# A change to a kernel

A Trainium2 kernel in raw Bass. Each change is traced through the code before it is run; then its result is given, and at the end why.

## The inputs

From the reference program:

~~~python
D_MODEL = 1024
BATCH = 1
SEQ = 1024
DEPTH = 1
DEC_BATCH = 1
DEC_SEQ = 64
PAST_LEN = 2048
CHUNK = 64
N_META = 16
EPS = 1e-6
D_POOL = D_MODEL // 2
POOL_WINDOWS = (2, 4, 8, 16)
N_POOL_GROUPS = len(POOL_WINDOWS)
POOL_GROUP_DIM = D_POOL // N_POOL_GROUPS
POOL_PAD = max(POOL_WINDOWS) - 1
GLA_HEADS = 4
GLA_DK = D_MODEL // 16
GLA_DV = D_MODEL // 8
D_QK = GLA_HEADS * GLA_DK
D_V = GLA_HEADS * GLA_DV
GATE_RANK = 16
GATE_TAU = 16.0
D_MIX = D_POOL + D_V
IN_SPLITS = (D_POOL, D_POOL + D_QK, D_POOL + 2 * D_QK, D_POOL + 2 * D_QK + D_V, D_POOL + 2 * D_QK + 2 * D_V)
D_IN = D_POOL + 2 * D_QK + 2 * D_V + GATE_RANK
N_GROUPS = 4
EXPERTS_PER_GROUP = 8
N_EXPERTS = N_GROUPS * EXPERTS_PER_GROUP
D_EXPERT = D_MODEL // 2
MOE_BLOCK = 128
kernel_name = 'hybrid_pool_gla_hiermoe_stream_step'
_drawn_inputs = setup_inputs
def setup_inputs(seed: int = 0) -> dict:
    key = jax.random.key(seed)
    ks = jax.random.split(key, 24)
    n = lambda i, shape: jax.random.normal(ks[i], shape, jnp.float32)
    return {
        'x_prompt': n(0, (BATCH, SEQ, D_MODEL)),
        'x_sample': n(1, (DEC_BATCH, DEC_SEQ, D_MODEL)),
        'state_pool': n(2, (DEPTH, DEC_BATCH, POOL_PAD, D_POOL)),
        'state_gla': n(3, (DEPTH, DEC_BATCH, GLA_HEADS, GLA_DK, GLA_DV)),
        'meta_tokens': n(4, (N_META, D_MODEL)),
        'norm_mix': 1.0 + 0.02 * n(5, (DEPTH, D_MODEL)),
        'w_in': n(6, (DEPTH, D_MODEL, D_IN)) * D_MODEL ** -0.5,
        'w_gate_up': n(7, (DEPTH, GATE_RANK, D_QK)) * GATE_RANK ** -0.5,
        'b_gate': 0.1 * n(8, (DEPTH, D_QK)),
        'w_pool': n(9, (DEPTH, N_POOL_GROUPS, POOL_GROUP_DIM, POOL_GROUP_DIM)) * POOL_GROUP_DIM ** -0.5,
        'pool_scale': 1.0 + 0.02 * n(10, (DEPTH, D_POOL)),
        'gla_norm': 1.0 + 0.02 * n(11, (DEPTH, D_V)),
        'w_out': n(12, (DEPTH, D_MIX, D_MODEL)) * D_MIX ** -0.5,
        'norm_ffn': 1.0 + 0.02 * n(13, (DEPTH, D_MODEL)),
        'w_router_group': n(14, (DEPTH, D_MODEL, N_GROUPS)) * D_MODEL ** -0.5,
        'b_router_group': 0.01 * n(15, (DEPTH, N_GROUPS)),
        'w_router_expert': n(16, (DEPTH, D_MODEL, N_EXPERTS)) * D_MODEL ** -0.5,
        'b_router_expert': 0.01 * n(17, (DEPTH, N_EXPERTS)),
        'w_expert_gate': n(18, (DEPTH, N_EXPERTS, D_MODEL, D_EXPERT)) * D_MODEL ** -0.5,
        'w_expert_up': n(19, (DEPTH, N_EXPERTS, D_MODEL, D_EXPERT)) * D_MODEL ** -0.5,
        'w_expert_down': n(20, (DEPTH, N_EXPERTS, D_EXPERT, D_MODEL)) * D_EXPERT ** -0.5,
        'norm_final': 1.0 + 0.02 * n(21, (D_MODEL,)),
    }
def setup_inputs(seed=0):
    import zlib
    import numpy as np
    out = dict(_drawn_inputs(seed))
    spreads = {}
    factors = {'gla_norm': 8.667,
     'b_router_group': 64.0,
     'b_router_expert': 5.051,
     'norm_final': 7.523,
     'pool_scale': 5.149,
     'norm_ffn': 2.994}
    for name, (base, spread) in spreads.items():
        noise = np.random.default_rng([zlib.crc32(name.encode()), seed]).standard_normal(out[name].shape)
        drawn = base * np.exp(spread * noise) if base else spread * noise
        out[name] = __import__('jax').numpy.asarray(drawn.astype(out[name].dtype))
    for name, factor in factors.items():
        out[name] = (out[name] * factor).astype(out[name].dtype)
    return out
~~~

## The kernel

This version passes the check below. Parts that the changes do not touch are left out, as marked.

~~~python
from contextlib import ExitStack
import concourse.bass as bass
from concourse import mybir
import numpy as np
F32 = mybir.dt.float32
BF16 = mybir.dt.bfloat16
I32 = mybir.dt.int32
ALU = mybir.AluOpType
ACT = mybir.ActivationFunctionType
AX = mybir.AxisListType
P = 128
D = 1024
KD = D // P
SEQ = 1024
SAMPLE = 64
CHUNK = 64
META = 16
PADS = CHUNK - META
TILES = (SAMPLE + PADS + META + SEQ) // P
EPS = 1e-6
D_POOL = D // 2
WINDOWS = (2, 4, 8, 16)
NG = len(WINDOWS)
HIST = max(WINDOWS) - 1
HEADS = 4
DK = D // 16
DV = D // 8
PAIRS = HEADS // 2
D_QK = HEADS * DK
D_V = HEADS * DV
RANK = 16
TAU = 16.0
D_IN = D_POOL + 2 * D_QK + 2 * D_V + RANK
U0, Q0, K0, V0, R0, Z0 = (0, D_POOL, D_POOL + D_QK, D_POOL + 2 * D_QK, D_POOL + 2 * D_QK + D_V, D_POOL + 2 * D_QK + 2 * D_V)
GROUPS = 4
PER_GROUP = 8
NE = GROUPS * PER_GROUP
FF = D // 2
KF = FF // P
NL = GROUPS + NE
BLOCK, STORE = 88, 96
TOKENS = SAMPLE + META + SEQ
PICKS = 2
EXTRA_PER_E = (TOKENS - 1) // BLOCK
EXTRA = (PICKS * TOKENS - 1) // BLOCK
PICK_ROWS = PICKS * TILES * P
EARLY_ROWS = PICK_ROWS - PICKS * P
OUT_ROWS = [SAMPLE] + [P] * (TILES - 1)
NO_ROW = 4096
QUEUES = 16
def gather_engine(slot):
    return 8 * (slot // 64) + slot // 4 % 8
def store_engine(slot):
    return slot * QUEUES // STORE
def slots_by_rank():
    load, free, order = [0] * QUEUES, list(range(BLOCK)), []
    while free:
        best = min(free, key=lambda j: (max(load[gather_engine(j)], load[store_engine(j)]), load[gather_engine(j)] + load[store_engine(j)], -j))
        load[gather_engine(best)] += 1
        load[store_engine(best)] += 1
        free.remove(best)
        order.append(best)
    return order
BIG = 3.0e38
SUMS_BUSY = 7
PE_TILES = {1: (0, 1), 3: (4, 5), 5: (6, 7), 7: (0, 1)}
PE_ORDER = sorted(PE_TILES)
DVE_ORDER = [i for i in range(TILES) if i not in PE_TILES]
START_BUSY, ROWS_BUSY = 54, 44
TG = 32
TG_AT = [(a, min(a + TG, BLOCK)) for a in range(0, BLOCK, TG)]
OWN = 3 * D // 8
REST = D // 4
REST_AT = [(6, 0), (7, 0), (6, REST)]
assert BLOCK <= STORE == P - TG == len(TG_AT) * TG and 2 * OWN + REST == D
_WIDTHS = [("ident", P), ("keep", PAIRS * P), ("causal", P), ("before", P), ("count_fix", NG * META),
           ("iota_block", STORE), ("iota_e", NE), ("first_g", GROUPS), ("first_e", PER_GROUP), ("pick", PICKS),
           ("valid", 1), ("block_edge", EXTRA_PER_E), ("iota_x", EXTRA), ("edge_x", EXTRA)]
COL = {}
# ... lines 80 to 83 left out
N_CONST = _at
def constants():
# ... lines 86 to 88 left out
    def put(name, v):
        c[:, COL[name][0]:COL[name][1]] = v
# ... lines 91 to 104 left out
    return c
def wait_parted(eng, sem, value, parted):
    eng.wait_ge(sem, value)
    if not isinstance(value, int):
        eng.sem_inc(parted, 1)
class Steps:
    def __init__(self, eng, sem):
        self.eng, self.sem, self.per, self.n, self.base = eng, sem, None, 0, 0
    def begin(self, i):
        self.n = 0
        self.base = i * self.per if self.per is not None else 0
    def __call__(self, ins):
        ins.then_inc(self.sem, 1)
        self.n += 1
    def settle(self):
        self.eng.wait_ge(self.sem, self.base + self.n)
    def then(self, ins):
        self(ins)
        self.settle()
    def end(self):
        assert self.per in (None, self.n)
        self.per = self.n
def build(nc, x_all, state_pool, state_gla, norm_mix, w_in, w_gate_up, b_gate, w_pool, pool_scale, gla_norm, w_out,
          norm_ffn, w_router, b_router, w_eg, w_eu, w_ed, norm_final, const,
          y_prompt, y_sample, pool_prompt, gla_prompt, pool_sample, gla_sample):
    hn_dram = nc.dram_tensor("hn_rows", (PICK_ROWS, D), F32, kind="Internal").ap()
    y_dram = nc.dram_tensor("pick_rows", (PICK_ROWS, D), F32, kind="Internal").ap()
    with ExitStack() as ctx:
        def sb(name, shape, dt=F32):
            return ctx.enter_context(nc.sbuf_tensor(name, shape, dt))
        def sem(name):
            return ctx.enter_context(nc.semaphore(name))
        bank = [ctx.enter_context(nc.psum_tensor(f"bank{n}", [P, 512], F32)) for n in range(8)]
        sc_bank, o_bank, kv_bank = (bank[5], bank[4]), (bank[4], bank[6]), (bank[3], bank[2])
        def o_of(r):
            return o_bank[r][:, 0:PAIRS * P].rearrange("p (a n) -> p a n", a=PAIRS)
        arena = sb("arena", [P, KD * D_IN + KD * D])
        w_in_sb = arena[:, 0:KD * D_IN].rearrange("p (k n) -> p k n", k=KD)
        w_out_sb = arena[:, KD * D_IN:KD * D_IN + KD * D].rearrange("p (k n) -> p k n", k=KD)
        EW = KD * FF
# ... lines 145 to 149 left out
        def con(name, rows=P):
            return cst[0:rows, COL[name][0]:COL[name][1]]
# ... lines 152 to 183 left out
        v_sb = kz_v[:, 2 * PAIRS * P:]
        sc = sb("sc", [P, HEADS, P])
# ... lines 186 to 212 left out
        M = sb("M", [P, PICKS, GROUPS, PER_GROUP])
        M_bf = sb("M_bf", [P, NE], BF16)
        M_tok = sb("M_tok", [P, PICKS, NE])
        R = sb("R", [P, NE])
# ... lines 217 to 227 left out
        NP = TILES * PICKS
        free_work = gate_work[:, :, :, :].rearrange("p s a n -> p (s a n)")
        at = [0, NP * NE, NP * NE + EXTRA * NE]
# ... lines 231 to 239 left out
        x_of = sb("x_of", [P, EXTRA])
        v_spare = kz_v[:, :]
        spare = window_work[:, :, :, :].rearrange("p s g n -> p (s g n)")
        lanes = [spare[:, 0:D], xs[:, :, :].rearrange("p k n -> p (k n)")]
        rows = [lanes[b][0:BLOCK, :] for b in range(2)]
        slotsT = [xnT[:, :, 0:STORE], hnT[:, :, 0:STORE]]
        rowsT = [xnT[:, :, 0:BLOCK], hnT[:, :, 0:BLOCK]]
        first_bank = (bank[0], bank[5])
        first_sel = gate_work[:, 0, 0, 0:BLOCK]
        sig = mixT[:, 0:3, :].rearrange("p k n -> p (k n)")
        gs = mixT[:, 3:6, :].rearrange("p k n -> p (k n)")
        hid = [osq[:, 0:3, :].rearrange("p k n -> p (k n)"), silu_r[:, 0:3, :].rearrange("p k n -> p (k n)")]
        ye = [v_spare[0:STORE, :], hs[0:STORE, :, :].rearrange("p k n -> p (k n)")]
        NH = KF * BLOCK
        assert NH <= 3 * P
        first_idx = sb("first_idx", [P, 1], I32)
        rows_idx = [sb(f"rows_idx{b}", [P, 1], I32) for b in range(2)]
        pick_idx = [sb(f"pick_idx{b}", [STORE, 1], I32) for b in range(2)]
        idx_xf = sb("idx_xf", [STORE, EXTRA])
        idx_xi = sb("idx_xi", [STORE, EXTRA], I32)
        x_lo = sb("x_lo", [P, EXTRA])
        x_hi = sb("x_hi", [P, EXTRA])
        x_at = sb("x_at", [P, 4])
        def lot(n):
            return arena[:, n * D:(n + 1) * D]
        y1 = [lot(2 * i) for i in range(TILES)]
        y2 = [lot(2 * i + 1) for i in range(TILES)]
        g_fin = lot(2 * TILES)
        fss = sb("fss", [P, TILES])
        fss_half = sb("fss_half", [P, len(PE_TILES)])
        diag = [lot(20)[:, n * P:(n + 1) * P] for n in range(PICKS * len(PE_TILES))]
        def half_row(h):
            return slice(h * D // 2, (h + 1) * D // 2)
        def outs_of(i):
            return i + 1 + len([n for n in PE_ORDER if n <= i])
        names = ("""ident_in consts_in gate_small_in state_small_in late_small_in xs_half_ready history_in x0_in x1_in x_rest_in w_z_in w_qk_in w_u_in w_r_in w_v_in
            w_out_in w_out_scaled hn_stored
            pe_xT pe_z pe_gate pe_qk pe_u pe_r pe_v pe_pool pe_kT pe_scores pe_kv pe_o pe_ones pe_wout pe_hT
            pe_router pe_rank pe_idx first_idx_ready first_sel_ready first_rows_zero pads_zero tile_out diag_ready pe_sums y_first_in lanes_skipped pe_half_out pe_own_T pe_first_rows pe_hist_T pe_small_T
            setup_dve setup_pool w_up_zero z_ready qk_ready ge_ready eb_ready enb_ready edec_ready u_ready er_ready v_ready kz_ready
            osq_ready rs_ready xs_ready hs_ready rexp_ready
            xnT_ready ga_ready cum_ready dec_ready qi_ready ki_ready kdec_ready sums_ready pooled_ready silu_ready
            mixp_ready mixo_ready h_added hnT_ready logits_ready routes_ready onehot_ready sc_ready sB_ready sA_ready idx_added
            u_kept own_added own_rstd_ready s_sample_ready pool_out_ready outs_stored idx_ready slots_ready
            parted dve_front dve_back dve_back_o dve_rank dve_once dve_moe dve_fin act_front act_back act_once act_fin history_kept pool_steps
            pe_eT rows_free pe_g pe_u2 pe_d sig_ready hid_ready eT_ready ye_ready row_idx_ready
            x_tab_dve x_tab_pe x_idx_ready x_w x_rows x_pe x_dve x_act x_stored x_pool pick_idx_ready
            fin_ready frstd_ready g_fin_in""").split()
        s = {n: sem(n) for n in names}
        g_in = [sem(f"g_in{b}") for b in range(2)]
        u_in = [sem(f"u_in{b}") for b in range(2)]
        d_in = [sem(f"d_in{b}") for b in range(2)]
        rows_in = [sem(f"rows_in{b}") for b in range(2)]
        ye_stored = [sem(f"ye_stored{b}") for b in range(2)]
        y_in = [sem(f"y_in{i}") for i in range(TILES)]
        w_in_v = w_in.rearrange("(p k) n -> p k n", k=KD)
        ZQ = 4
        ZC = P // ZQ
        GATE_SMALL, STATE_SMALL, LATE_SMALL = 1 + ZQ, 4, 7
        TABLE_STEPS = 10
        X_STEPS = 6
        YE_STEPS = 2 + len(TG_AT)
        block = ctx.enter_context(nc.Block())
        @block.sync
        def _(sp):
            x_tiles = x_all.rearrange("(t p) n -> p t n", p=P)
            sp.dma_start(h_all[:, 0, :], x_tiles[:, 0, :]).then_inc(s["x0_in"], 16)
            sp.dma_start(ident, const[:, COL["ident"][0]:COL["ident"][1]]).then_inc(s["ident_in"], 16)
            gate_small = [
                (b_gate_sb[:, :], b_gate.rearrange("(g p) -> p g", p=P)),
                *[(w_up_sb[q * ZC + ZC - RANK:(q + 1) * ZC, :], w_gate_up) for q in range(ZQ)],
            ]
            state_small = [
                (pool_in, state_pool),
                (sA[:, 0, :], state_gla[0:2].rearrange("h k v -> (h k) v")),
                (sA[:, 1, :], state_gla[2:4].rearrange("h k v -> (h k) v")),
                (w_pool_sb[:, :, :], w_pool.rearrange("g c d -> c g d")),
            ]
            late_small = [
                (mix_scale[:, 0:NG], pool_scale.rearrange("(g p) -> p g", p=P)),
                (mix_scale[:, NG:], gla_norm.rearrange("(g p) -> p g", p=P)),
                (g_ffn[:, :], norm_ffn.rearrange("(p k) -> p k", k=KD)),
                (w_r_sb[:, :, :], w_router.rearrange("(p k) n -> p k n", k=KD)),
                (b_r_sb[:, :], b_router.partition_broadcast(P)),
                (w_r_own[:, :, :], w_router.rearrange("(k p) n -> p k n", p=P)),
                (g_ffn_own[:, :], norm_ffn.rearrange("(k p) -> p k", p=P)),
            ]
            assert (len(gate_small), len(state_small), len(late_small)) == (GATE_SMALL, STATE_SMALL, LATE_SMALL)
            def load_w_in(name, a, b):
                sp.dma_start(w_in_sb[:, :, a:b], w_in_v[:, :, a:b]).then_inc(s[name], 16)
            with nc.allow_non_contiguous_dma("vectors of a few elements per partition"):
# ... lines 331 to 353 left out
            def load_weights(t, b):
# ... lines 355 to 359 left out
                if not isinstance(t, int):
                    sp.wait_ge(s["pe_u2"], 2 * (e - 1))
                sp.dma_start(wu[b], w_eu[bass.ds(e * D, D), :].rearrange("(p k) n -> p k n", k=KD)).then_inc(u_in[b], 16)
                if isinstance(t, int) and b == 1:
                    sp.wait_ge(rows_in[1], 16)
                if not isinstance(t, int):
                    sp.wait_ge(s["pe_d"], e - 1)
                sp.dma_start(wd[b], w_ed[bass.ds(e * FF, FF), :].rearrange("(k p) n -> p k n", p=P)).then_inc(d_in[b], 16)
            sp.wait_ge(s["pe_v"], TILES)
# ... lines 369 to 376 left out
            with sp.Fori(1, NE // 2) as t:
                for b in range(2):
                    sp.wait_ge(s["pe_g"], 2 * t + b - 1)
                    load_weights(t, b)
            sp.wait_ge(s["slots_ready"], 1)
            n_x = sp.value_load(steer[0:1, 0:1], min_val=0, max_val=EXTRA)
            sp.wait_ge(s["pe_d"], NE)
            with sp.If(n_x > 0):
                with sp.Fori(0, EXTRA) as n:
                    with sp.If(n < n_x):
# ... lines 387 to 389 left out
                        sp.dma_start(wd[0], w_ed[bass.ds(e * FF, FF), :].rearrange("(k p) n -> p k n", p=P)).then_inc(s["x_w"], 16)
                        wait_parted(sp, s["x_stored"], 16 * n + 16, s["parted"])
            sp.dma_start(g_fin, norm_final.partition_broadcast(P)).then_inc(s["g_fin_in"], 16)
            sp.wait_ge(s["pads_zero"], 16 * PICKS)
# ... lines 394 to 407 left out
        def _(pool):
            pool.memset(w_up_sb[:, :], 0.0).then_inc(s["w_up_zero"], 1)
            pool.memset(sc[:, :, :], 0.0).then_inc(s["setup_pool"], 1)
            pool.memset(sB[:, :, :], 0.0).then_inc(s["setup_pool"], 1)
            pool.memset(sum2[:, :, 0:1], 0.0).then_inc(s["setup_pool"], 1)
            pool.memset(idx_i[:, :], NO_ROW).then_inc(s["lanes_skipped"], 1)
            pool.memset(kz_v[:, PAIRS * P:2 * PAIRS * P], 0.0).then_inc(s["lanes_skipped"], 1)
            def windows(i, first=False):
                pool.wait_ge(s["u_ready"], i + 1)
                w = HIST + P
                g = s["pool_steps"]
                nc.gpsimd.tensor_tensor(sum2[:, :, 1:w], u_ext[:, :, 1:w], u_ext[:, :, 0:w - 1], ALU.add).then_inc(g, 1)
                pool.wait_ge(g, 3 * i + 1)
                nc.gpsimd.tensor_tensor(sum4[:, 1:, 3:w], sum2[:, 1:, 3:w], sum2[:, 1:, 1:w - 2], ALU.add).then_inc(g, 1)
                pool.wait_ge(g, 3 * i + 2)
                nc.gpsimd.tensor_tensor(sum2[:, 2:, 7:w], sum4[:, 2:, 7:w], sum4[:, 2:, 3:w - 4], ALU.add).then_inc(g, 1)
                pool.wait_ge(g, 3 * i + 3)
                nc.gpsimd.tensor_tensor(sum4[:, 3:, 15:w], sum2[:, 3:, 15:w], sum2[:, 3:, 7:w - 8], ALU.add).then_inc(s["sums_ready"], 1)
# ... lines 426 to 429 left out
            def gather(t, b):
# ... lines 431 to 437 left out
                else:
                    index = rows_idx[b][:, :]
                    nc.gpsimd.tensor_copy(index, idx_i[:, bass.ds(e, 1)]).then_inc(s["row_idx_ready"], 1)
                    wait_parted(pool, s["row_idx_ready"], e - 5, s["parted"])
                nc.gpsimd.indirect_dma_start(lanes[b], None, rows_of, bass.IndirectOffsetOnAxis(ap=index, axis=0),
                                             bounds_check=(EARLY_ROWS if isinstance(t, int) and e == 0 else PICK_ROWS) - 1, oob_is_err=False).then_inc(rows_in[b], 16)
            def scatter(t, b, first=False):
                e = 2 * t + b
                if not first:
                    wait_parted(pool, ye_stored[b], 16 * t, s["parted"])
                nc.gpsimd.tensor_copy(pick_idx[b][:, :], idx_i[0:STORE, bass.ds(e, 1)]).then_inc(s["pick_idx_ready"], 1)
                wait_parted(pool, s["pick_idx_ready"], e + 1, s["parted"])
                wait_parted(pool, s["ye_ready"], YE_STEPS * (e + 1), s["parted"])
                nc.gpsimd.indirect_dma_start(y_dram, bass.IndirectOffsetOnAxis(ap=pick_idx[b][:, :], axis=0), ye[b], None,
                                             bounds_check=PICK_ROWS - 1, oob_is_err=False).then_inc(ye_stored[b], 16)
# ... lines 453 to 462 left out
            gather(0, 1)
            pool.wait_ge(s["pe_eT"], 1)
            gather(1, 0)
            pool.wait_ge(s["rows_free"], 1)
            gather(1, 1)
            scatter(0, 0, first=True)
            pool.wait_ge(s["rows_free"], 2)
            gather(2, 0)
            scatter(0, 1, first=True)
            pool.wait_ge(s["rows_free"], 3)
            gather(2, 1)
            scatter(1, 0)
            with pool.Fori(3, NE // 2) as t:
                for b in range(2):
                    wait_parted(pool, s["rows_free"], 2 * t + b - 2, s["parted"])
                    gather(t, b)
                    scatter(t - 2 + b, 1 - b)
# ... lines 480 to 484 left out
            pool.wait_ge(s["x_idx_ready"], 1)
            pool.wait_ge(s["rows_free"], NE - 1)
            with pool.If(n_x > 0):
                with pool.Fori(0, EXTRA) as n:
                    with pool.If(n < n_x):
                        nc.gpsimd.tensor_copy(rows_idx[0][0:STORE, :], idx_xi[:, bass.ds(n, 1)]).then_inc(s["x_pool"], 1)
                        wait_parted(pool, s["x_pool"], n + 1, s["parted"])
                        nc.gpsimd.indirect_dma_start(lanes[0][0:STORE, :], None, hn_dram, bass.IndirectOffsetOnAxis(ap=rows_idx[0][0:STORE, :], axis=0),
                                                     bounds_check=PICK_ROWS - 1, oob_is_err=False).then_inc(s["x_rows"], 16)
                        wait_parted(pool, s["x_act"], (1 + YE_STEPS) * (n + 1), s["parted"])
                        nc.gpsimd.indirect_dma_start(y_dram, bass.IndirectOffsetOnAxis(ap=rows_idx[0][0:STORE, :], axis=0), ye[0], None,
                                                     bounds_check=PICK_ROWS - 1, oob_is_err=False).then_inc(s["x_stored"], 16)
                        wait_parted(pool, s["x_stored"], 16 * n + 16, s["parted"])
        @block.scalar
        def _(act):
            A = nc.scalar.activation
# ... lines 501 to 504 left out
            def rstd(steps, x, squares, out):
                steps.then(A(squares, x, ACT.Square, scale=D ** -0.5, accum_out=out))
                steps.then(A(out, out, ACT.Ln, bias=eps[:, 0:1]))
                steps(A(out, out, ACT.Exp, scale=-0.5))
                wait_parted(act, steps.sem, steps.base + steps.n, s["parted"])
            def x_scale(steps, i, first=False):
                x = h_all[:, bass.ds(i, 1), :]
                if not first:
                    wait_parted(act, s["pe_xT"], 2 * i, s["parted"])
                rstd(steps, x.rearrange("p a n -> p (a n)"), xs[:, :, :].rearrange("p k n -> p (k n)"), xss[:, 0:1])
                k = slice(0, KD // 2 if first else KD)
                A(xs[:, k, :], x.rearrange("t a (p k) -> t (a k) p", k=KD)[:, k, :], ACT.Copy, scale=xss[:, 0:1]).then_inc(s["xs_ready"], 1)
            def scale_w_out(a, b):
                for k in range(a, b):
                    A(w_out_sb[:, k, :], w_out_sb[:, k, :], ACT.Copy, scale=mix_scale[:, k:k + 1]).then_inc(s["w_out_scaled"], 1)
            def front_z(i, first=False):
                act.wait_ge(s["pe_z"], i + 1)
                if not first:
                    act.wait_ge(s["pe_gate"], i)
                A(z_sb[:, :], bank[3][:, 0:P], ACT.Copy).then_inc(s["z_ready"], 1)
# ... lines 525 to 537 left out
            def front_u(i, first=False):
                if not first:
                    act.wait_ge(s["pooled_ready"], i)
                    act.wait_ge(s["u_kept"], 1)
                    A(u_ext[:, :, 0:HIST], u_ext[:, :, P:P + HIST], ACT.Copy).then_inc(s["history_kept"], 1)
                    act.wait_ge(s["history_kept"], i)
                act.wait_ge(s["pe_u"], i + 1)
                A(u_ext[:, :, HIST:HIST + P], bank[4][:, :].rearrange("p (g n) -> p g n", g=NG), ACT.Copy).then_inc(s["u_ready"], 1)
            def front_r(i, first=False):
                act.wait_ge(s["pe_r"], i + 1)
                if not first:
                    act.wait_ge(s["mixo_ready"], i)
                A(er[:, :, :].rearrange("p h n -> p (h n)"), bank[5][:, :], ACT.Exp, scale=-1.0).then_inc(s["er_ready"], 1)
            def front_pool(i, first=False, mix=mixT):
                act.wait_ge(s["pe_pool"], i + 1)
                if not first and mix is mixT:
                    act.wait_ge(s["pe_wout"], i)
                A(mix[:, 0:NG, :].rearrange("p g n -> p (g n)"), bank[4][:, :], ACT.Copy).then_inc(s["mixp_ready"], 1)
            def front_end(i, first=False):
                act.wait_ge(s["pe_v"], i + 1)
                if not first:
                    act.wait_ge(s["pe_o"], i)
                A(v_sb[:, :], bank[6][:, :], ACT.Copy).then_inc(s["v_ready"], 1)
                act.wait_ge(s["pe_kT"], i + 1)
                A(kz[:, :], bank[2][:, 0:PAIRS * P], ACT.Copy).then_inc(s["kz_ready"], 1)
                act.wait_ge(s["pe_o"], i + 1)
                if not first:
                    act.wait_ge(s["pe_ones"], i)
                for r in range(2):
                    A(osq[:, r::2, :], o_of(r), ACT.Square).then_inc(s["osq_ready"], 1)
            def back_h(j, first=False):
                act.wait_ge(s["h_added"], j + 1)
                if not first:
                    act.wait_ge(s["pe_hT"], 2 * j)
                    wait_parted(act, s["hn_stored"], 16 * PICKS * j, s["parted"])
                h = h_all[:, bass.ds(j, 1), :]
                rstd(back, h.rearrange("p a n -> p (a n)"), hs[:, :, :].rearrange("p k n -> p (k n)"), hss[:, 0:1])
                A(hs[:, :, :], h.rearrange("t a (p k) -> t (a k) p", k=KD), ACT.Copy, scale=hss[:, 0:1]).then_inc(s["hs_ready"], 1)
                act.wait_ge(s["hs_ready"], j + 1)
                for k in range(PICKS):
                    act.dma_start(hn_dram[bass.ds(j * (PICKS * P) + k * P, P), :], hs[:, :, :].rearrange("p k n -> p (k n)")).then_inc(s["hn_stored"], 16)
            def back_o(j, steps=back):
                act.wait_ge(s["pe_ones"], j + 1)
                flat = rs[:, :, :].rearrange("p h n -> p (h n)")
                steps.then(A(flat, bank[5][:, :], ACT.Ln, bias=eps[:, 0:1]))
                A(flat, flat, ACT.Exp, scale=-0.5).then_inc(s["rs_ready"], 1)
            def back_router(j):
                act.wait_ge(s["logits_ready"], j + 1)
                A(eG[:, :], dG[:, :], ACT.Exp, accum_out=rt[:, 8:9]).then_inc(s["rexp_ready"], 1)
                A(rt[:, 9:10], rt[:, 7:8], ACT.Exp).then_inc(s["rexp_ready"], 1)
# ... lines 588 to 618 left out
            def own_squares(half):
                act.wait_ge(s["own_added"], half + 1)
                once(A(er[:, :, :].rearrange("p h n -> p (h n)"), h_all[:, TILES - 1, half * 512:(half + 1) * 512], ACT.Square, scale=D ** -0.5,
                       accum_out=ss_own[:, half:half + 1]))
                once.settle()
# ... lines 624 to 711 left out
        def _(dve):
            V = nc.vector
# ... lines 714 to 725 left out
            def x_turned(i, first=False):
                if not first:
                    dve.wait_ge(s["pe_v"], i)
                for half in range(2):
                    dve.wait_ge(s["pe_xT"], 2 * i + half + 1)
                    k = slice(half * KD // 2, (half + 1) * KD // 2)
                    V.tensor_tensor(xnT[:, k, :], bank[half][:, :].rearrange("p (k n) -> p k n", n=P),
                                    g_mix[:, k].unsqueeze(2).to_broadcast([P, KD // 2, P]), ALU.mult).then_inc(s["xnT_ready"], 1)
            def front_gates(i, first=False):
                dve.wait_ge(s["pe_gate"], i + 1)
                pre = bank[3][:, P:P + PAIRS * P].rearrange("p (a n) -> p a n", a=PAIRS)
                bias = b_gate_sb[:, :].unsqueeze(2).to_broadcast([P, PAIRS, P])
                front.then(V.tensor_tensor(gx[:, :, :], pre, bias, ALU.add))
                V.scalar_tensor_tensor(out=ga[:, :, :], in0=gx[:, :, :], scalar=-1.0, in1=gx[:, :, :], op0=ALU.mult, op1=ALU.max).then_inc(s["ga_ready"], 1)
# ... lines 740 to 776 left out
            def front_silu(i):
                dve.wait_ge(s["er_ready"], i + 1)
                flat = er[:, :, :].rearrange("p h n -> p (h n)")
                front.then(V.tensor_scalar(flat, flat, 1.0, None, ALU.add))
                front.then(V.reciprocal(flat, flat))
                V.tensor_tensor(silu_r[:, :, :].rearrange("p h n -> p (h n)"), bank[5][:, :], flat, ALU.mult).then_inc(s["silu_ready"], 1)
            def update(out, state, last_col, kv, signal):
                for p in range(PAIRS):
                    ins = V.scalar_tensor_tensor(out=out[:, p, :], in0=state[:, p, :], scalar=eb[:, p, last_col:last_col + 1],
                                                 in1=kv[:, p * DV:(p + 1) * DV], op0=ALU.mult, op1=ALU.add)
                    if p == PAIRS - 1:
                        ins.then_inc(signal, 1)
                    else:
                        front(ins)
# ... lines 791 to 806 left out
            def front_state(i, first=False):
                dve.wait_ge(s["pe_o"], i + 1)
                if not first:
                    dve.wait_ge(s["sB_ready"], i)
                    front.settle()
                update(sA, sB, P - 1, kv_bank[1], s["sA_ready"])
            def back_o(j, steps=back, mix=mixT):
                dve.wait_ge(s["rs_ready"], j + 1)
                flat = rs[:, :, :].rearrange("p h n -> p (h n)")
                steps.then(V.tensor_tensor(flat, flat, silu_r[:, :, :].rearrange("p h n -> p (h n)"), ALU.mult))
                steps(V.tensor_tensor(mix[:, NG::2, :], o_of(0), rs[:, 0::2, :], ALU.mult))
                V.tensor_tensor(mix[:, NG + 1::2, :], o_of(1), rs[:, 1::2, :], ALU.mult).then_inc(s["mixo_ready"], 1)
            def back_h(j):
                dve.wait_ge(s["pe_wout"], j + 1)
                h = h_all[:, bass.ds(j, 1), :].rearrange("p a n -> p (a n)")
                back(V.tensor_tensor(h[:, 0:512], bank[0][:, :], h[:, 0:512], ALU.add))
                V.tensor_tensor(h[:, 512:D], bank[1][:, :], h[:, 512:D], ALU.add).then_inc(s["h_added"], 1)
            def back_turned(j, first=False):
                if not first:
                    dve.wait_ge(s["pe_router"], j)
                for half in range(2):
                    dve.wait_ge(s["pe_hT"], 2 * j + half + 1)
                    k = slice(half * KD // 2, (half + 1) * KD // 2)
                    V.tensor_tensor(hnT[:, k, :], bank[half][:, :].rearrange("p (k n) -> p k n", n=P),
                                    g_ffn[:, k].unsqueeze(2).to_broadcast([P, KD // 2, P]), ALU.mult).then_inc(s["hnT_ready"], 1)
            def first_of(step, values, top, order, marks, out, valid=None):
                step.then(V.tensor_reduce(top, values, AX.X, ALU.max))
                step.then(V.scalar_tensor_tensor(out=marks, in0=values, scalar=top, in1=order, op0=ALU.is_ge, op1=ALU.mult))
                step.then(V.tensor_reduce(rt[:, 0:1], marks, AX.X, ALU.max))
                if valid is None:
                    step.then(V.tensor_scalar(out, marks, rt[:, 0:1], None, ALU.is_equal))
                else:
                    step.then(V.tensor_scalar(out, marks, rt[:, 0:1], valid, ALU.is_equal, ALU.mult))
            def own_added(half):
                dve.wait_ge(s["pe_half_out"], half + 1)
                h = h_all[:, TILES - 1, half * 512:(half + 1) * 512]
                V.tensor_tensor(h, bank[2 + half][:, :], h, ALU.add).then_inc(s["own_added"], 1)
            def own_turned(half):
                if half == 0:
                    dve.wait_ge(s["pe_router"], TILES - 1)
                dve.wait_ge(s["pe_own_T"], half + 1)
                k = slice(half * KD // 2, (half + 1) * KD // 2)
                V.tensor_tensor(hnT[:, k, :], bank[4 + half][:, :].rearrange("p (k n) -> p k n", n=P),
                                g_ffn_own[:, k].unsqueeze(2).to_broadcast([P, KD // 2, P]), ALU.mult).then_inc(s["hnT_ready"], 1)
# ... lines 851 to 880 left out
            def back_weights(j):
                dve.wait_ge(s["rexp_ready"], 2 * j + 2)
                rank.then(V.tensor_scalar(rt[:, 4:5], rt[:, 9:10], 1.0, rt[:, 8:9], ALU.add, ALU.mult))
                rank.then(V.reciprocal(rt[:, 5:6], rt[:, 4:5]))
                gates = gate_all[:, bass.ds(j, 1), :].rearrange("p a k -> p (a k)")
                rank(V.tensor_copy(gates[:, 0:1], rt[:, 5:6]))
                rank(V.tensor_tensor(gates[:, 1:2], rt[:, 5:6], rt[:, 9:10], ALU.mult))
# ... lines 888 to 919 left out
            def back_idx(j):
                dve.wait_ge(s["pe_idx"], j + 1)
                rank(V.tensor_scalar(token[:, :], token[:, :], float(PICKS * P), None, ALU.add))
                V.tensor_tensor(idx_f[0:STORE, :], idx_f[0:STORE, :], bank[7][0:STORE, 192:192 + NE], ALU.add).then_inc(s["idx_added"], 1)
# ... lines 924 to 956 left out
            V.tensor_copy(before_bf[:, :], con("before")).then_inc(s["setup_dve"], 1)
# ... lines 958 to 996 left out
            def first_rows_turned():
                for half in range(2):
                    if half == 0:
                        dve.wait_ge(s["pe_first_rows"], 1)
                    else:
                        dve.wait_ge(s["pe_eT"], 1)
                    k = slice(half * KD // 2, (half + 1) * KD // 2)
                    V.tensor_tensor(rowsT[0][:, k, :], first_bank[half][:, 0:4 * BLOCK].rearrange("p (k n) -> p k n", n=BLOCK),
                                    g_ffn[:, k].unsqueeze(2).to_broadcast([P, KD // 2, BLOCK]), ALU.mult).then_inc(s["eT_ready"], 1)
            def rows_turned(t, b):
                e = 2 * t + b
                dve.wait_ge(rows_in[b], 16 * t + 16)
                for a in range(0, STORE, TG):
                    by_k = lanes[b][a:a + TG, :].rearrange("t (k p) -> t k p", k=KD)
                    for q in range(0, P, TG):
                        ins = V.transpose(slotsT[b][q:q + TG, :, a:a + TG], by_k[:, :, q:q + TG])
                        if (a, q) == (STORE - TG, P - TG):
                            ins.then_inc(s["rows_free"], 1)
                        else:
                            moe(ins)
                dve.wait_ge(s["rows_free"], e)
                moe.settle()
                for half in range(2):
                    k = slice(half * KD // 2, (half + 1) * KD // 2)
                    V.tensor_tensor(rowsT[b][:, k, :], rowsT[b][:, k, :], g_ffn[:, k].unsqueeze(2).to_broadcast([P, KD // 2, BLOCK]),
                                    ALU.mult).then_inc(s["eT_ready"], 1)
            first_rows_turned()
            dve.wait_ge(s["pe_idx"], TILES)
# ... lines 1025 to 1030 left out
            def expert(t, b, last=False):
# ... lines 1032 to 1034 left out
                if not (first or last):
                    rows_turned(t + b, 1 - b)
                dve.wait_ge(s["sig_ready"], e + 1)
                moe.then(V.tensor_scalar(gs[:, 0:NH], sig[:, 0:NH], 1.0, None, ALU.add))
                moe.then(V.reciprocal(gs[:, 0:NH], gs[:, 0:NH]))
                moe.then(V.tensor_tensor(gs[:, 0:NH], bank[2 + b][:, 0:NH], gs[:, 0:NH], ALU.mult))
                for half in range(2):
                    dve.wait_ge(s["pe_u2"], 2 * e + half + 1)
                    part = slice(half * NH // 2, (half + 1) * NH // 2)
                    V.tensor_tensor(hid[b][:, part], bank[4 + half][:, 0:NH // 2], gs[:, part], ALU.mult).then_inc(s["hid_ready"], 1)
                if first:
                    rows_turned(0, 1)
                if not last:
                    moe.end()
                else:
                    dve.wait_ge(s["pe_d"], NE)
                    dve.wait_ge(ye_stored[b], 16 * t)
                    V.tensor_copy(ye[b][0:BLOCK, OWN:2 * OWN], bank[7][0:BLOCK, 0:OWN]).then_inc(s["ye_ready"], 1)
                    for (a, z), (n, c) in zip(TG_AT, REST_AT):
                        if n == 7:
                            V.tensor_copy(ye[b][a:z, 2 * OWN:D], bank[n][STORE:STORE + z - a, c:c + REST]).then_inc(s["ye_ready"], 1)
            expert(0, 0)
            expert(0, 1)
# ... lines 1058 to 1118 left out
            with dve.If(n_x > 0):
                with dve.Fori(0, EXTRA) as n:
                    with dve.If(n < n_x):
                        c = X_STEPS * n + TILES
                        st = [0]
                        def step(ins):
                            ins.then_inc(s["x_dve"], 1)
                            st[0] += 1
                            wait_parted(dve, s["x_dve"], c + st[0], s["parted"])
                        dve.wait_ge(s["x_pe"], 4 * n + 1)
                        for half in range(2):
# ... lines 1130 to 1139 left out
            def combine(i):
                if i == 0:
                    dve.wait_ge(s["y_first_in"], 16)
                else:
                    dve.wait_ge(y_in[i], 16 * PICKS)
                r = OUT_ROWS[i]
                final.then(V.scalar_tensor_tensor(out=y1[i][0:r, :], in0=y1[i][0:r, :], scalar=gate_all[0:r, i, 0:1], in1=h_all[0:r, i, :],
                                                  op0=ALU.mult, op1=ALU.add))
                if i == 0:
                    dve.wait_ge(y_in[0], 16)
                V.scalar_tensor_tensor(out=y1[i][0:r, :], in0=y2[i][0:r, :], scalar=gate_all[0:r, i, 1:2], in1=y1[i][0:r, :],
                                       op0=ALU.mult, op1=ALU.add).then_inc(s["fin_ready"], 1)
            def normalize(i):
                dve.wait_ge(s["frstd_ready"], i + 1)
                if i in PE_TILES:
                    for h, n in enumerate(PE_TILES[i]):
                        V.scalar_tensor_tensor(out=y2[i][:, half_row(h)], in0=bank[n][:, :], scalar=fss[:, i:i + 1], in1=g_fin[:, half_row(h)],
                                               op0=ALU.mult, op1=ALU.mult).then_inc(s["tile_out"], 1)
                    return
                r = OUT_ROWS[i]
                V.scalar_tensor_tensor(out=y2[i][0:r, :], in0=y1[i][0:r, :], scalar=fss[0:r, i:i + 1], in1=g_fin[0:r, :],
                                       op0=ALU.mult, op1=ALU.mult).then_inc(s["tile_out"], 1)
# ... lines 1162 to 1177 left out
        def _(pe):
            mm = nc.tensor.matmul
            def turn(out, src, n):
                return nc.tensor.transpose(out, src, ident[0:n, 0:n])
            def keep_busy(n):
                for _ in range(n):
                    mm(bank[3][:, 0:P], ones_bf[:, :], ones_bf[:, :], start=True, stop=True)
            def turn_x(i, first=False):
                pe.wait_ge(s["xs_ready"], i + 1)
                for half in range(2):
                    if first and half == 1:
                        pe.wait_ge(s["xs_half_ready"], 1)
                    for k in range(4):
                        last = turn(bank[half][:, k * P:(k + 1) * P], xs[:, 4 * half + k, :], P)
                    last.then_inc(s["pe_xT"], 1)
            def features(out, a, b):
                for k in range(KD):
                    last = mm(out, w_in_sb[:, k, a:b], xnT[:, k, :], start=k == 0, stop=k == KD - 1)
                return last
            def proj_z(i, first=False):
                if first:
                    pe.wait_ge(s["w_z_in"], 16)
                pe.wait_ge(s["xnT_ready"], 2 * i + 2)
                for n in range(KD // ZQ):
                    for q in range(ZQ):
                        k = q * (KD // ZQ) + n
                        last = mm(bank[3][q * ZC:(q + 1) * ZC, 0:P], w_in_sb[:, k, D_IN - ZC:D_IN], xnT[:, k, :],
                                  start=n == 0, stop=n == KD // ZQ - 1)
                last.then_inc(s["pe_z"], 1)
# ... lines 1207 to 1223 left out
            def proj_u(i, first=False):
                if first:
                    pe.wait_ge(s["w_u_in"], 16)
                else:
                    pe.wait_ge(s["mixo_ready"], i)
                for m in range(NG):
                    last = features(bank[4][:, m * P:(m + 1) * P], U0 + m * P, U0 + (m + 1) * P)
                last.then_inc(s["pe_u"], 1)
            def proj_r(i, first=False):
                if first:
                    pe.wait_ge(s["w_r_in"], 16)
                for m in range(HEADS):
                    last = features(bank[5][:, m * P:(m + 1) * P], R0 + m * P, R0 + (m + 1) * P)
                last.then_inc(s["pe_r"], 1)
            def proj_v(i, a, b, first=False):
                if first:
                    pe.wait_ge(s["w_v_in"], 16)
                for k in range(a, b):
                    last = mm(bank[6][:, :], xnT[:, k, :], w_in_sb[:, k, V0:R0], start=k == 0, stop=k == KD - 1)
                if b == KD:
                    last.then_inc(s["pe_v"], 1)
            def pool_mix(i):
                pe.wait_ge(s["pooled_ready"], i + 1)
                for g in range(NG):
                    last = mm(bank[4][:, g * P:(g + 1) * P], w_pool_sb[:, g, :], pooled[:, g, :], start=True, stop=True)
                last.then_inc(s["pe_pool"], 1)
            def turn_k(i):
                pe.wait_ge(s["kdec_ready"], i + 1)
                for p in range(PAIRS):
                    last = turn(bank[2][:, p * P:(p + 1) * P], k_dec[:, p, :], P)
                last.then_inc(s["pe_kT"], 1)
            def half(n):
                return slice(n * CHUNK, (n + 1) * CHUNK)
            def scores(i):
                pe.wait_ge(s["qi_ready"], i + 1)
                pe.wait_ge(s["ki_ready"], i + 1)
                pe.wait_ge(s["silu_ready"], i + 1)
                wait_parted(pe, s["mixp_ready"], i + 1, s["parted"])
                for p in range(PAIRS):
                    for c in range(2):
                        for r in range(2):
                            last = mm(sc_bank[r][half(c), p * CHUNK:(p + 1) * CHUNK], k_i[half(r), p, half(c)], q_i[half(r), p, half(c)],
                                      start=True, stop=True)
                last.then_inc(s["pe_scores"], 1)
            def chunk_products(i):
                pe.wait_ge(s["v_ready"], i + 1)
                wait_parted(pe, s["kz_ready"], i + 1, s["parted"])
                for p in range(PAIRS):
                    for r in range(2):
                        h = 2 * p + r
                        for c in range(2):
                            last = mm(kv_bank[c][half(r), p * DV:(p + 1) * DV], kz[half(c), h * DK:(h + 1) * DK], v_sb[half(c), h * DV:(h + 1) * DV],
                                      start=True, stop=True)
                last.then_inc(s["pe_kv"], 1)
            def outputs(i, first=False):
                pe.wait_ge(s["sc_ready"], 4 * i + 4)
                for p in range(PAIRS):
                    for r in range(2):
                        h = 2 * p + r
                        mm(o_of(r)[:, p, :], v_sb[:, h * DV:(h + 1) * DV], sc[:, h, :], start=p == 0, stop=False, skip_group_check=True)
                if first:
                    pe.wait_ge(s["setup_pool"], 2)
                    pe.wait_ge(s["s_sample_ready"], 1)
                else:
                    pe.wait_ge(s["sB_ready"], i)
                    wait_parted(pe, s["sA_ready"], i, s["parted"])
                for p in range(PAIRS):
                    for c, state in ((0, sA), (1, sB)):
                        for d in range(2):
                            for r in range(2):
                                last = mm(o_of(r)[half(d), p, half(c)], state[half(r), p, half(d)], q_i[half(r), p, half(c)],
                                          start=False, stop=True, skip_group_check=True)
                last.then_inc(s["pe_o"], 1)
            def head_means(j):
                pe.wait_ge(s["osq_ready"], 2 * j + 2)
                mm(bank[5][:, :], one_dv[:, :], osq[:, :, :].rearrange("p h n -> p (h n)"), start=True, stop=True).then_inc(s["pe_ones"], 1)
            def out_step(n, k, out, mix):
                return mm(out[:, :], mix[:, k, :], w_out_sb[:, k, n * 512:(n + 1) * 512], start=k == 0, stop=k == KD - 1)
            def project_out(j):
                pe.wait_ge(s["mixo_ready"], j + 1)
                pe.wait_ge(s["w_out_scaled"], KD)
                for n in range(2):
                    for k in range(KD):
                        done = out_step(n, k, bank[n], mixT)
                done.then_inc(s["pe_wout"], 1)
            def turn_own(half):
                pe.wait_ge(s["own_added"], half + 1)
                for k in range(4):
                    c = (4 * half + k) * P
                    last = turn(bank[4 + half][:, k * P:(k + 1) * P], h_all[:, TILES - 1, c:c + P], P)
                last.then_inc(s["pe_own_T"], 1)
            def router_own(half):
                pe.wait_ge(s["hnT_ready"], 2 * TILES - 1 + half)
                for k in range(half * KD // 2, (half + 1) * KD // 2):
                    for q in range(4):
                        own = slice(q * TG, (q + 1) * TG)
                        last = mm(bank[1][own, 0:NL], hnT[:, k, own], w_r_own[:, k, :], start=k == 0, stop=k == KD - 1)
                return last
            def turn_h(j):
                pe.wait_ge(s["hs_ready"], j + 1)
                for half in range(2):
                    for k in range(4):
                        last = turn(bank[half][:, k * P:(k + 1) * P], hs[:, 4 * half + k, :], P)
                    last.then_inc(s["pe_hT"], 1)
            def router(j):
                pe.wait_ge(s["hnT_ready"], 2 * j + 2)
                pe.wait_ge(s["idx_added"], j + 1)
                for k in range(KD):
                    for q in range(4):
                        own = slice(q * TG, (q + 1) * TG)
                        last = mm(bank[7][own, 0:NL], hnT[:, k, own], w_r_sb[:, k, :], start=k == 0, stop=k == KD - 1)
                last.then_inc(s["pe_router"], 1)
            def ranks(j):
                pe.wait_ge(s["routes_ready"], j + 1)
                mm(bank[7][:, 64:64 + NE], before_bf[:, :], M_bf[:, :], start=True, stop=True)
                mm(bank[7][:, 128:128 + NE], ones_bf[:, :], M_bf[:, :], start=True, stop=True).then_inc(s["pe_rank"], 1)
            def mark(j):
                pe.wait_ge(s["onehot_ready"], j + 1)
                for k in range(PICKS):
                    last = mm(bank[7][0:STORE, 192:192 + NE], at_rank[:, k, :], M_tok[:, k, :], start=k == 0, stop=k == PICKS - 1)
                last.then_inc(s["pe_idx"], 1)
            def turn_history():
                for g in range(NG):
                    last = turn(bank[7][:, g * HIST:(g + 1) * HIST], pool_in[:, g * P:(g + 1) * P], HIST)
                last.then_inc(s["pe_hist_T"], 1)
# ... lines 1349 to 1438 left out
            for half in range(2):
# ... lines 1440 to 1442 left out
                if half == 0:
                    last.then_inc(s["pe_first_rows"], 1)
            last.then_inc(s["pe_eT"], 1)
            mark(j)
            STRIPS = 2
            SW = P // STRIPS
            HALVES = (range(0, KF // 2), range(KF // 2, KF))
            def up(out, w, b, blocks=range(KF), first=False):
                for n, m in enumerate(blocks):
                    for k in range(KD):
                        if first and n == 0 and k == KD // 2:
                            pe.wait_ge(s["eT_ready"], 2)
                        for q in range(STRIPS):
                            last = mm(out[q * SW:(q + 1) * SW, n * BLOCK:(n + 1) * BLOCK], w[:, k, m * P + q * SW:m * P + (q + 1) * SW],
                                      rowsT[b][:, k, :], start=k == 0, stop=k == KD - 1)
                return last
            def down(b, hid_count=None):
                def tokens(k, g):
                    a, z = TG_AT[g]
                    return hid[b][:, k * BLOCK + a:k * BLOCK + z]
                def own(k, half):
                    for g, (a, z) in enumerate(TG_AT):
                        last = mm(bank[6 + half][a:z, 0:OWN], tokens(k, g), wd[b][:, k, half * OWN:(half + 1) * OWN],
                                  start=k == 0, stop=k == KF - 1)
                    return last
                def rest(k, g):
                    n, c = REST_AT[g]
                    a, z = TG_AT[g]
                    return mm(bank[n][STORE:STORE + z - a, c:c + REST], tokens(k, g), wd[b][:, k, 2 * OWN:D], start=k == 0 and c == 0,
                              stop=k == KF - 1, skip_group_check=True)
                for k in range(KF):
                    if hid_count is not None and k % 2 == 0:
                        pe.wait_ge(s["hid_ready"], hid_count + k // 2)
                    own(k, 0)
                    rest(k, 0)
# ... lines 1478 to 1481 left out
            def expert(t, b, last=False):
                e = 2 * t + b
                first = isinstance(e, int) and e == 0
                pe.wait_ge(s["eT_ready"], 1 if first else 2 * e + 2)
                pe.wait_ge(g_in[b], 16 * t + 16)
                up(bank[2 + b], wg[b], b, first=first).then_inc(s["pe_g"], 1)
                pe.wait_ge(u_in[b], 16 * t + 16)
                if first:
                    pe.wait_ge(s["pool_out_ready"], 2)
                for half in range(2):
                    up(bank[4 + half], wu[b], b, HALVES[half]).then_inc(s["pe_u2"], 1)
                pe.wait_ge(d_in[b], 16 * t + 16)
                if not (isinstance(t, int) and e == 0):
                    pe.wait_ge(s["ye_ready"], YE_STEPS * e)
                down(b, 2 * e + 1).then_inc(s["pe_d"], 1)
            expert(0, 0)
            expert(0, 1)
# ... lines 1499 to 1504 left out
            n_x = pe.value_load(steer[0:1, 0:1], min_val=0, max_val=EXTRA)
            pe.wait_ge(s["ye_ready"], YE_STEPS * NE)
            with pe.If(n_x > 0):
                with pe.Fori(0, NP) as n:
                    pe.wait_ge(s["x_tab_dve"], TABLE_STEPS * n + TABLE_STEPS - 1)
                    mm(bank[7][0:STORE, 0:EXTRA], at_rank[:, 0, :], x_hi[:, :], start=True, stop=True).then_inc(s["x_tab_pe"], 1)
                pe.nop()
            with pe.If(n_x > 0):
# ... lines 1513 to 1529 left out
            for n, i in enumerate(PE_ORDER):
# ... lines 1531 to 1533 left out
                for h, m in enumerate(PE_TILES[i]):
                    mm(bank[m][:, :], ident, h_all[:, i, half_row(h)], start=True, stop=False)
                    mm(bank[m][:, :], diag[PICKS * n], y1[i][:, half_row(h)], start=False, stop=False)
                    mm(bank[m][:, :], diag[PICKS * n + 1], y2[i][:, half_row(h)], start=False, stop=True).then_inc(s["pe_sums"], 1)
def kernel(**inputs):
    import concourse.bacc as bacc
# ... lines 1540 to 1565 left out
    for name, v in data.items():
        v = np.ascontiguousarray(v)
        arrays[f"in_{name}"] = v
        args.append(nc.dram_tensor(f"in_{name}", v.shape, F32, kind="ExternalInput").ap())
# ... lines 1570 to 1572 left out
    for name, shape, _ in outs:
        args.append(nc.dram_tensor(f"out_{name}", shape, F32, kind="ExternalOutput").ap())
# ... lines 1575 to 1578 left out
~~~

## The check

Each version is built for the chip and then run in the instruction-level simulator with its race detector on. The run must end, and the outputs must be finite and agree with the reference within bounds. A version can fail by a data race, a semaphore race, a deadlock, NaN or inf, wrong values, a read of memory that it has not written, or a refusal by the build. The simulator fills memory that was never written with NaN and refuses most reads of bytes that still belong to an earlier tile.

## Change 1, to the kernel above

~~~diff
--- before.py
+++ after.py
@@ -282,7 +282,7 @@
             mixp_ready mixo_ready h_added hnT_ready logits_ready routes_ready onehot_ready sc_ready sB_ready sA_ready idx_added
             u_kept own_added own_rstd_ready s_sample_ready pool_out_ready outs_stored idx_ready slots_ready
             parted dve_front dve_back dve_back_o dve_rank dve_once dve_moe dve_fin act_front act_back act_once act_fin history_kept pool_steps
-            pe_eT rows_free pe_g pe_u2 pe_d sig_ready hid_ready eT_ready ye_ready row_idx_ready
+            pe_crossed pe_eT rows_free pe_g pe_u2 pe_d sig_ready hid_ready eT_ready ye_ready row_idx_ready
             x_tab_dve x_tab_pe x_idx_ready x_w x_rows x_pe x_dve x_act x_stored x_pool pick_idx_ready
             fin_ready frstd_ready g_fin_in""").split()
         s = {n: sem(n) for n in names}
@@ -1276,11 +1276,21 @@
                                       start=True, stop=True)
                 last.then_inc(s["pe_kv"], 1)
             def outputs(i, first=False):
-                pe.wait_ge(s["sc_ready"], 4 * i + 4)
+                def within(p, r, c, start):
+                    for d in range(2):
+                        at = (2 * p + r) * DV + d * DV // 2
+                        last = mm(o_of(r)[half(d), p, half(c)], v_sb[half(c), at:at + DV // 2], sc[half(c), 2 * p + r, half(c)],
+                                  start=start, stop=False, skip_group_check=True)
+                    return last
+                wait_parted(pe, s["sc_ready"], 4 * i + 4, s["parted"])
                 for p in range(PAIRS):
                     for r in range(2):
-                        h = 2 * p + r
-                        mm(o_of(r)[:, p, :], v_sb[:, h * DV:(h + 1) * DV], sc[:, h, :], start=p == 0, stop=False, skip_group_check=True)
+                        last = within(p, r, 1 - r, p == 0)
+                last.then_inc(s["pe_crossed"], 1)
+                wait_parted(pe, s["pe_crossed"], i + 1, s["parted"])
+                for p in range(PAIRS):
+                    for r in range(2):
+                        within(p, r, r, False)
                 if first:
                     pe.wait_ge(s["setup_pool"], 2)
                     pe.wait_ge(s["s_sample_ready"], 1)
~~~

### Trace

**Step 1. The hunks.**
- Hunk 1 adds `pe_crossed` to the semaphore names.
- Hunk 2 is in `outputs` on the tensor queue. The wait on `sc_ready` becomes `wait_parted` with the same value. The four matmuls over 128 keys, which wrote `o_of(r)[:, p, :]` from `v_sb` and `sc`, become `within(p, r, c, start)`: two 64x64 matmuls for each (p, r, c).
- A first pass runs c = 1-r, then increments and waits on `pe_crossed`. A second pass runs c = r. The state matmuls that follow are unchanged. PSUM: `o_bank` = banks 4 and 6, columns 0 to 255.

**Step 2. The new semaphore.** It is created by `s = {n: sem(n) for n in names}`. Can it exceed the 256 on the core, of which some are reserved? The list holds somewhat over 130 names, and the five pairs plus nine `y_in` add 19, so there is room. Its only increment is `last.then_inc(s["pe_crossed"], 1)`, and its only wait is in the same function. No other increment can meet that wait.

**Step 3. Wait values.** One call of `outputs(i)` gives one increment.
- Trip 0: wait for 1 after one increment.
- Trip 4: wait for 5 after five.
- Trip 8 (TILES = 1152/128 = 9): wait for 9 after nine.

Is `outputs` called exactly once per tile? The calling code is partly left out. But `last.then_inc(s["pe_o"], 1)` ends the same function, and `front_end` waits `s["pe_o"], i + 1`, so the existing count already has that form.

Could the tensor queue block itself? The increment rides on a matmul issued before the wait, whose operands are already released by `sc_ready` and, for `v_sb`, by `v_ready`. That matmul can finish without anything after the wait.

`wait_parted` adds `sem_inc(parted, 1)` only for a register value. No printed line waits on `parted`, so the extra counts meet nothing. The value `4 * i + 4` is unchanged.

**Step 4. Shapes and operands.** Take p=1, r=1, c=0, d=1.
- `at` = 3·128 + 64 = 448, and the slice 448:512 ends exactly at the 512 columns of `v_sb`.
- Stationary: `v_sb[0:64, 448:512]`, 64x64.
- Moving: `sc[0:64, 3, 0:64]`, 64x64.
- Output: bank 6, partitions 64 to 127, columns 128 to 191.

The smallest case, p=0, r=0, d=0, starts at column 0. Operands start at partition 64c and outputs at 64d, so each matmul's row and column tile follows from those starts, as the Trainium skill's TensorE page requires. `half` is the function defined above. A later `for half in range(2)` in the same scope rebinds that name, but the retained state loop calls `half(d)` inside `outputs` too, so no call of `outputs` can come after the rebinding.

**Step 5. Is the arithmetic equal?** The old matmul contracted all 128 keys against all 128 queries. The new one contracts only the keys and queries of one chunk. Does this lose the off-diagonal blocks of `sc`?

`scores` produces only `sc_bank[r][half(c), p * CHUNK:(p + 1) * CHUNK]` from `k_i[..., half(c)]` and `q_i[..., half(c)]`. So only same-chunk products exist. The rest of `sc` comes from `pool.memset(sc[:, :, :], 0.0)`. The line that copies scores into `sc` is left out, but the PSUM source holds no cross-chunk values that it could copy. Cross-chunk terms enter through `state` sA for c=0 and sB for c=1, unchanged. The dropped terms are zeros.

Coverage: for r=0, pass one gives c=1 and pass two c=0; for r=1, the reverse. With p in {0,1} and d in {0,1}, each bank gets all 256 columns on all 128 partitions once.

**Step 6. Accumulation bits.** Bank 4 (r=0):
- p=0, c=1, d=0 with start=True clears quadrants 0 and 1 over the whole bank, then writes columns 64 to 127.
- d=1 does the same for quadrants 2 and 3. Its clear does not reach quadrants 0 and 1, so the d=0 result keeps its bits.
- p=1, c=1, start=False: columns 192 to 255 have clear bits, so they are overwritten.
- Pass two, p=0, c=0: columns 0 to 63 are clear and overwritten. For p=1, columns 128 to 191 likewise.
- The state matmuls with start=False find set bits everywhere and add.

Bank 6 (r=1) runs the same with c=0 first: columns 0 to 63 with start, then 128 to 191, then 64 to 127 and 192 to 255. No second clear falls on a written column. The scores left earlier in bank 4 lose their bits in the first two clears, so none of them is added.

**Step 7. Row tiles in one bank.** Two 64-row tiles can run together, and the PSUM page of the Trainium skill says that different row tiles may not write one bank at the same time. Does any pair do so?

Pass one: r=0 uses rows 64 to 127 into bank 4, and r=1 uses rows 0 to 63 into bank 6. Each bank sees one row tile.
Pass two: r=0 uses rows 0 to 63 into bank 4, and r=1 rows 64 to 127 into bank 6. Each bank changes its row tile here. `wait_parted(pe, s["pe_crossed"], i + 1, s["parted"])` stands between.

The increment sits on the last matmul of pass one, which is in bank 6. Does it cover bank 4? The TensorE page states that matmuls start and end in program order, so the last completion covers the earlier seven. The update is on the matmul itself, not on a trailing nop.

The state matmuls use `state[half(r), ...]`, that is row tile r into bank r: the row tile of pass two. No change of row tile occurs there. Two d values in one bank are column tiles on disjoint partitions, which may run together.

**Step 8. Neighbours before pass one.** Bank 4 last held scores of r=1 from rows 64 to 127 and, before that, pool results. `scores` waits `mixp_ready`, and the vector engine's reads of the scores should end before its four `sc_ready` increments. Those copy lines are left out, but the old matmuls relied on this same count and wrote a superset of these bytes. Bank 6 held `proj_v`, whose completion and copy are behind `v_ready`, awaited in `chunk_products`. That function fills banks 2 and 3, so its row tiles do not meet banks 4 and 6.

After `outputs`, the readers `A(osq[:, r::2, :], o_of(r), ...)` and `back_o` are gated by `pe_o` and later signals. The final increment of `pe_o` is still on the last state matmul.

**Step 9. Reads before writes.** The diagonal blocks of `sc` and all of `v_sb` are the only new reads, and both are subsets of the old ones. No wait was removed: `sc_ready`, `setup_pool`, `s_sample_ready`, `sB_ready` and `sA_ready` all remain ahead of their consumers.

**Step 10. Weighing.** The riskiest new access is pass two's write of bank 4 from rows 0 to 63 just after pass one wrote it from rows 64 to 127. The wait on `pe_crossed` closes it, given in-order matmul completion. The bit sequence and the coverage both come out whole. What remains uncertain is the left-out calling code and how the builder treats the register-valued waits, whose form matches `chunk_products`. The forecast is a pass.

Verdict before the run: it passes the check (chance of passing: 90 in 100).

### Result

The version passed the check. It also gave the right result on a Trainium2 chip.

## Why change 1 passed

A near version failed with a data race:

~~~text
PsumBankConflict: PSUM bank conflict (core 0): PE WRITE(bank4) and the earlier PE WRITE(bank4) both use PSUM bank 4, partitions 0-31, and nothing orders them: the earlier instruction is PE instruction #211 and engine PE is only synchronized with PE instructions through #202. PSUM collision: two Tensor Engine matmuls from different row tiles (stationary operands at SBUF partitions 0 and 64, tiling mode 64x64) write the same PSUM bank quadrant (partitions 0-63 and 0-63) without ordering. The PE array runs different row tiles of one tiling mode concurrently; on trn2 this is NRT error 1004 (PSUM_COLLISION) at 4 or more fp32 columns per matmul and silently wrong sums at 1-2 columns.
[cut]
~~~

From that version to this one:

~~~diff
--- before.py
+++ after.py
@@ -283,5 +283,5 @@
             u_kept own_added own_rstd_ready s_sample_ready pool_out_ready outs_stored idx_ready slots_ready
             parted dve_front dve_back dve_back_o dve_rank dve_once dve_moe dve_fin act_front act_back act_once act_fin history_kept pool_steps
-            pe_eT rows_free pe_g pe_u2 pe_d sig_ready hid_ready eT_ready ye_ready row_idx_ready
+            pe_crossed pe_eT rows_free pe_g pe_u2 pe_d sig_ready hid_ready eT_ready ye_ready row_idx_ready
             x_tab_dve x_tab_pe x_idx_ready x_w x_rows x_pe x_dve x_act x_stored x_pool pick_idx_ready
             fin_ready frstd_ready g_fin_in""").split()
@@ -1277,12 +1277,19 @@
                 last.then_inc(s["pe_kv"], 1)
             def outputs(i, first=False):
+                def within(p, r, c, start):
+                    for d in range(2):
+                        at = (2 * p + r) * DV + d * DV // 2
+                        last = mm(o_of(r)[half(d), p, half(c)], v_sb[half(c), at:at + DV // 2], sc[half(c), 2 * p + r, half(c)],
+                                  start=start, stop=False, skip_group_check=True)
+                    return last
                 wait_parted(pe, s["sc_ready"], 4 * i + 4, s["parted"])
                 for p in range(PAIRS):
-                    for turn_about in range(2):
-                        for r in range(2):
-                            h, c = 2 * p + r, turn_about ^ r
-                            for d in range(2):
-                                mm(o_of(r)[half(d), p, half(c)], v_sb[half(c), h * DV + d * DV // 2:h * DV + (d + 1) * DV // 2], sc[half(c), h, half(c)],
-                                   start=p == 0 and turn_about == 0, stop=False, skip_group_check=True)
+                    for r in range(2):
+                        last = within(p, r, 1 - r, p == 0)
+                last.then_inc(s["pe_crossed"], 1)
+                wait_parted(pe, s["pe_crossed"], i + 1, s["parted"])
+                for p in range(PAIRS):
+                    for r in range(2):
+                        within(p, r, r, False)
                 if first:
                     pe.wait_ge(s["setup_pool"], 2)
~~~

The easiest place to break is the change of row tile inside one PSUM bank. For `o_of(0)` (bank 4), pass one contracts `c = 1`, with stationary operands at partition 64. Pass two contracts `c = 0`, at partition 0. Bank 6 is the mirror.

The deciding rule is on the PSUM page of the Trainium skill, and the message repeats it: different row tiles of one tiling mode may not write one bank quadrant at the same time, and software must order them. Here `last.then_inc(s["pe_crossed"], 1)` and the wait for `i + 1` order them. The increment sits on the eighth matmul of pass one, and matmuls complete in program order. Pass two and the state matmuls both use `half(r)`, so one crossing per call is enough.

The near version took `c = turn_about ^ r` inside each `p`, with no wait between these matmuls. Bank 4 was written from rows 0, then from rows 64, and again so for `p = 1`. The message names PE writes to bank 4 with operands at 0 and 64, and PE synchronized only through #202, before #211. The loop trip of the pair is not named; likely it is `p = 0`, `d = 0`, across the step of `turn_about`.

The kernel before the change was safe there because its in-chunk matmuls contracted all 128 rows.

The trace in hindsight. The forecast was right. Step 7 decided it: it found the single row-tile change in each bank and closed it with the `pe_crossed` wait and in-order completion. Step 6 rightly closed the accumulate bits. Recounted: 136 names plus 19 semaphores, nine tiles, and eight matmuls in pass one all agree. Steps 3, 5 and 8 leaned on left-out lines: the calls of `outputs`, the copy into `sc`, and the four `sc_ready` increments. The pass settles these doubts for the simulator, and the right result on the chip agrees for that run.

To carry over. When a full-height matmul is split into 64-row pieces that accumulate in one PSUM bank, list the row tile of each write to that bank in issue order, the following group included, and look for a wait on a matmul's completion or an explicit drain at every change of row tile within one tiling mode and one bank quadrant.
